# A change to a kernel

A Trainium2 kernel in raw Bass. Each change is traced through the code before it is run; then its result is given, and at the end why.

## The inputs

From the reference program:

~~~python
D_MODEL = 1024
BATCH = 1
SEQ = 512
DEPTH = 2
DEC_BATCH = 8
DEC_SEQ = 8
PAST_LEN = 1024
PAGE_SIZE = 128
N_MIXERS = 2
N_ATTN_LAYERS = (DEPTH + 1) // 2
N_RWKV_LAYERS = DEPTH // 2
HEAD_DIM = 64
N_HEADS = D_MODEL // HEAD_DIM
N_KV_HEADS = 4
GROUP = N_HEADS // N_KV_HEADS
WINDOW = 128
BLOCK = WINDOW
N_BUCKETS = 32
MAX_DISTANCE = 128
RWKV_HEAD = 64
RWKV_HEADS = D_MODEL // RWKV_HEAD
LORA_DECAY = 64
LORA_AAA = 64
LORA_MV = 32
LORA_GATE = 160
GN_EPS = 64e-5
D_FF = -(-8 * D_MODEL // (3 * 256)) * 256
ALPHA = (2 * DEPTH) ** 0.25
BETA = (8 * DEPTH) ** -0.25
LN_EPS = 1e-5
kernel_name = 'hybrid_swa_sink_rwkv7_deepnorm_step'
~~~

The reference program's inputs, by name, type and shape:

~~~text
x_prompt: float32 [1, 512, 1024]
x_sample: float32 [8, 8, 1024]
cache_win_k: float32 [1, 8, 128, 4, 64]
cache_win_v: float32 [1, 8, 128, 4, 64]
state_shift: float32 [1, 8, 1024]
state_wkv: float32 [1, 8, 16, 64, 64]
rel_bias: float32 [32, 16]
ln_g: float32 [2, 2, 1024]
ln_b: float32 [2, 2, 1024]
attn_w_qkv: float32 [1, 1024, 1536]
attn_b_qkv: float32 [1, 1536]
attn_w_o: float32 [1, 1024, 1024]
attn_b_o: float32 [1, 1024]
attn_sinks: float32 [1, 16]
rwkv_mix: float32 [1, 6, 1024]
rwkv_w_rkv: float32 [1, 3, 1024, 1024]
rwkv_w0: float32 [1, 1024]
rwkv_w1: float32 [1, 1024, 64]
rwkv_w2: float32 [1, 64, 1024]
rwkv_a0: float32 [1, 1024]
rwkv_a1: float32 [1, 1024, 64]
rwkv_a2: float32 [1, 64, 1024]
rwkv_v0: float32 [0, 1024]
rwkv_v1: float32 [0, 1024, 32]
rwkv_v2: float32 [0, 32, 1024]
rwkv_g1: float32 [1, 1024, 160]
rwkv_g2: float32 [1, 160, 1024]
rwkv_k_k: float32 [1, 1024]
rwkv_k_a: float32 [1, 1024]
rwkv_r_k: float32 [1, 16, 64]
rwkv_ln_w: float32 [1, 1024]
rwkv_ln_b: float32 [1, 1024]
rwkv_w_o: float32 [1, 1024, 1024]
ffn_w_gu: float32 [2, 1024, 5632]
ffn_w_down: float32 [2, 2816, 1024]
~~~

## The kernel

This version passes the check below. Parts that the changes do not touch are left out, as marked.

~~~python
from contextlib import ExitStack
import numpy as np
import concourse.bass as bass
from concourse import mybir
from concourse.alu_op_type import AluOpType as ALU
F32 = mybir.dt.float32
F32R = mybir.dt.float32r
ACT = mybir.ActivationFunctionType
AX_X = mybir.AxisListType.X
P = 128
D = 1024
KB = D // P
SEQ = 512
DB, DT = 8, 8
NS = DB * DT
T = SEQ + NS
TH = T // 2
HEADS = 16
KV = 4
GROUP = HEADS // KV
HD = 64
WIN = 128
NBUCKET = 32
FF = 2816
FB = FF // P
QKV = (HEADS + 2 * KV) * HD
QB = QKV // P
KEYS = WIN + DT
CH = 64
NCH = SEQ // CH
PADP = NCH * (CH + 1)
PADT = PADP + DB * (DT + 1)
NPAIR = HEADS // 2
LEVELS = 6
L_DECAY, L_AAA, L_GATE = 64, 64, 160
ALPHA = 4 ** 0.25
KAPPA = float(np.exp(-0.5))
NEG = -1e30
TOEP = 384
(R_LNG, R_LNB, R_BQ, R_BKV, R_BO, R_MIX, R_W0, R_A0, R_KK, R_KA, R_RK, R_GW, R_GB, R_SHIFT) = (
    0, 4, 8, 9, 10, 11, 17, 18, 19, 20, 21, 22, 23, 24)
NROW = 32
def constant_layout():
    sizes = [("ident", P), ("ident2", HD), ("bdones", P), ("mean", P), ("strict_p", P), ("incl_p", HD),
             ("strict_s", P), ("incl_s", HD), ("levels", LEVELS * P), ("level0", HD), ("seqmask", DB), ("headmask", 2),
             ("eps", 2), ("reset", PADT)]
    at, out = 0, {}
    for name, n in sizes:
        out[name] = (at, at + n)
        at += n
    return out, at
def t5_bucket(d):
    exact = NBUCKET // 2
    df = np.maximum(d, 1).astype(np.float32)
    large = exact + (np.log(df / np.float32(exact)) / np.float32(np.log(WIN / exact))
                     * np.float32(NBUCKET - exact)).astype(np.int32)
    return np.where(d < exact, d, np.minimum(large, NBUCKET - 1))
def constants():
    cols, width = constant_layout()
    c = np.zeros((P, width), np.float32)
    def put(name, a):
        lo, hi = cols[name]
        c[:a.shape[0], lo:hi] = a.reshape(a.shape[0], -1)
# ... lines 64 to 84 left out
    put("eps", np.tile([1e-5, 64e-5], (P, 1)))
# ... lines 86 to 88 left out
    put("reset", np.tile(reset, (P, 1)))
    return c
def bucket_table():
    onehot = np.zeros((NBUCKET + 1, TOEP), np.float32)
    for y in range(TOEP):
        d = 2 * WIN - 1 - y
        onehot[t5_bucket(np.array(d)) if 0 <= d < WIN else NBUCKET, y] = 1
    return onehot
def build_program(nc, ins, outs, scratch):
    cols, width = constant_layout()
    ctx = ExitStack()
    with ctx:
        def sb(name, shape, dt=F32):
            return ctx.enter_context(nc.sbuf_tensor(name, shape, dt))
        def sem(name):
            return ctx.enter_context(nc.semaphore(name))
        def region(*tensors):
            with ExitStack() as scope:
                return [scope.enter_context(nc.sbuf_tensor(n, s, d)) for n, s, d in tensors]
        cst = sb("cst", [P, width])
        def const(name):
            lo, hi = cols[name]
            return cst[:, lo:hi]
# ... lines 112 to 117 left out
        KMAX = FB // 2
# ... lines 119 to 127 left out
        kk, bb, cc, zr, zbd, bbd, kbd, vbd, btm, ktm, vtm, vtc, lzb, lzk = region(*wkv1)
        x, raw, wh, wl, xh, xl, lnw = [ctx.enter_context(nc.sbuf_tensor(n, s, d)) for n, s, d in dense]
# ... lines 130 to 139 left out
            ("cv", [P, DB, KV * HD], F32), ("ckT", [P, 2, DB, KEYS], F32), ("qs", [P, 2, DB, GROUP * DT], F32), ("stat", [P, 2, 5, 8], F32))
        hh, hl = region(("hh", [P, FB, T], F32R), ("hl", [P, FB, T], F32R))
        gbuf, hbuf = lnw[:, 0:2, :], lnw[:, 2:4, :]
        yout, = region(("yout", [P, 5, D], F32))
        rr, kx, vv, sg = [ctx.enter_context(nc.sbuf_tensor(n, s, F32)) for n, s in (
            ("rr", [P, KB, T]), ("kx", [P, KB, T]), ("vv", [P, KB, T]), ("sg", [P, 2, T]))]
        xx, mf, mt, twa, wa2, shc, sho = region(
            ("xx", [P, KB, T], F32), ("mf", [P, 2, T], F32), ("mt", [P, 2, T], F32), ("twa", [P, T], F32),
            ("wa2", [P, D], F32), ("shc", [P, KB, 9], F32), ("sho", [9, D], F32))
        g2a, g2b, fin = region(("g2a", [P, D], F32), ("g2b", [L_GATE - P, D], F32), ("fin", [P, 6, T], F32))
        lrb, lrk, ef, pc, kt, stat_out = [ctx.enter_context(nc.sbuf_tensor(n, s, F32)) for n, s in (
            ("lrb", [P, NPAIR, CH]), ("lrk", [P, NPAIR, CH]), ("ef", [P, 3, KB, CH]), ("pc", [P, NPAIR, DB]), ("kt", [P, NPAIR, CH]), ("stat_out", [P, NPAIR, HD]))]
        spc = bb[:, :, 0:SEQ].rearrange("p a (b k) -> p a b k", b=DB)
        lm, xc, xtb, yc, ybd, S_c, sbd = region(
            ("lm", [P, NPAIR, P], F32), ("xc", [P, 2, 2, NP2, CH], F32), ("xtb", [P, NPAIR, 2, CH], F32),
            ("yc", [P, NPAIR, CH], F32), ("ybd", [P, NPAIR, 2, CH], F32), ("S_c", [P, NPAIR, HD], F32),
            ("sbd", [P, NPAIR, 2, HD], F32))
        n0bd, s0bd, dpc = region(("n0bd", [P, 2, DB, 2, HD], F32), ("s0bd", [P, 2, DB, P], F32),
                                 ("dpc", [P, 2, DB, HD], F32))
# ... lines 159 to 161 left out
        def bkm(p, which):
            return n0bd[:, p % 2, :, which, :]
        ps = ctx.enter_context(nc.psum_tensor("ps", [P, 8, 512], F32))
        halves = [(0, 0), (1, TH)]
        top, low = slice(0, HD), slice(HD, P)
        def two(ap):
            return ap.rearrange("p a (h n) -> p (a h) n", h=2)
        def acc(a):
            return ps[:, 2 * a:2 * a + 2, 0:TH]
        def col(row, j):
            return prm[:, j, row:row + 1]
        class Phase:
            def __init__(self, name, slabs, kblocks, dmas=1):
                self.name, self.slabs, self.kb, self.dmas = name, slabs, kblocks, dmas
                self.ffn_up, self.ffn_down = name.startswith("gu"), name.startswith("dn")
        PH = {p.name: p for p in (
# ... lines 178 to 182 left out
        for ph in order:
# ... lines 184 to 191 left out
        def after(name):
            return order[[p.name for p in order].index(name) + 1]
# ... lines 194 to 202 left out
        op_hi = sem("op_hi")
        op_ready = sem("op_ready")
        stored = sem("stored")
        sems = {}
        def ev(name):
            if name not in sems:
                sems[name] = sem(name)
            return sems[name]
        KV_STORES = 16 * (2 + 2 * DB)
        STATE_STORES = 16 * (2 + 2 * NPAIR)
        outs_stored = [0]
        OP = {"x0": 0, "f0": 1, "r": 2, "k": 3, "v": 4, "z": 5, "f1": 6}
        block = ctx.enter_context(nc.Block())
        @block.sync
        def _(sp):
# ... lines 218 to 227 left out
            for at, count, src in rows:
                sp.dma_start(prow[at:at + count, :], src).then_inc(ev("p_in"), 16)
            for G in range(2):
                sp.dma_start(prow[R_BQ:R_BQ + 1, G * 512:(G + 1) * 512].rearrange("p (i h d) -> p i h d", i=GROUP, h=2),
                             ins["attn_b_qkv"][:, G * 512:(G + 1) * 512].rearrange("a (h i d) -> a i h d", h=2, i=GROUP)
                             ).then_inc(ev("p_in"), 16)
            sp.dma_start(prow[R_BKV:R_BKV + 1, 0:512], ins["attn_b_qkv"][:, D:QKV]).then_inc(ev("p_in"), 16)
            sp.dma_start(relb[0:NBUCKET, :], ins["rel_bias"]).then_inc(ev("b_in"), 16)
            sp.dma_start(onehot[:], ins["onehot"]).then_inc(ev("b_in"), 16)
            sp.dma_start(sink[:], bass.AP(tensor=ins["attn_sinks"].tensor, offset=0, ap=[[0, P], [1, HEADS]])).then_inc(ev("s_in"), 16)
            sp.dma_start(sink_s[:], bass.AP(tensor=ins["attn_sinks"].tensor, offset=0, ap=[[1, HEADS], [0, DT], [1, 1]])
                         ).then_inc(ev("s_in"), 16)
            sp.dma_start(ck[:], ins["cache_win_k"].rearrange("a b w h d -> w (a b) (h d)")).then_inc(ev("cache_in"), 16)
            sp.dma_start(cv[:], ins["cache_win_v"].rearrange("a b w h d -> w (a b) (h d)")).then_inc(ev("cache_in"), 16)
            wq = ins["attn_w_qkv"].rearrange("a (k p) n -> p (a k) n", p=P)
            for G in range(2):
                heads = wq[:, :, G * 512:(G + 1) * 512].rearrange("p k (h i d) -> p k h (i d)", h=2, i=GROUP)
                with nc.sync.Fori(0, 2) as i:
                    for s in range(2):
                        sp.wait_ge(raw_free, 2 * i + (4 * G + s + 1))
                        for h in range(2):
                            sp.dma_start(raw[:, s, 0:KB, h * HD:(h + 1) * HD],
                                         heads[:, :, h, bass.ds((2 * i + s) * HD, HD)]).then_inc(raw_in[s], 16)
            with nc.sync.Fori(0, 2) as i:
                for s in range(2):
                    sp.wait_ge(raw_free, 2 * i + (KB + s + 1))
                    for h in range(2):
                        sp.dma_start(raw[:, s, 0:KB, h * HD:(h + 1) * HD],
                                     wq[:, :, bass.ds((2 * i + s) * P + (D + h * HD), HD)]).then_inc(raw_in[s], 16)
            wo = ins["attn_w_o"].rearrange("a (G h i d) n -> h d (a G) i n", G=2, h=2, i=GROUP)
            with nc.sync.Fori(0, KB // 2) as i:
                for s in range(2):
                    sp.wait_ge(raw_free, 2 * i + (PH["wo"].n0 + s + 1))
                    for h in range(2):
                        for G in range(2):
                            sp.dma_start(raw[h * HD:(h + 1) * HD, s, G * GROUP:(G + 1) * GROUP, :],
                                         wo[h, :, G, :, bass.ds((2 * i + s) * P, P)]).then_inc(raw_in[s], 16)
            def ffn(up, down, layer):
                wgu = ins["ffn_w_gu"][layer].rearrange("(k p) (u n) -> u p k n", p=P, u=2)
                with nc.sync.Fori(0, FB) as i:
                    for s in range(2):
                        sp.wait_ge(raw_free, 2 * i + (up.n0 + s + 1))
                        sp.dma_start(raw[:, s, 0:KB, :], wgu[s, :, :, bass.ds(i * P, P)]).then_inc(raw_in[s], 16)
                wd = ins["ffn_w_down"][layer].rearrange("(u k p) n -> u p k n", p=P, u=2)
                with nc.sync.Fori(0, KB) as i:
                    for s in range(2):
                        sp.wait_ge(raw_free, 2 * i + (down.n0 + s + 1))
                        sp.dma_start(raw[:, s, :, :], wd[s, :, :, bass.ds(i * P, P)]).then_inc(raw_in[s], 16)
            ffn(PH["gu0"], PH["dn0"], 0)
            def square(ph, w):
                v = w.rearrange("(k p) n -> p k n", p=P)
                with nc.sync.Fori(0, KB // 2) as i:
                    for s in range(2):
                        sp.wait_ge(raw_free, 2 * i + (ph.n0 + s + 1))
                        sp.dma_start(raw[:, s, 0:KB, :], v[:, :, bass.ds((2 * i + s) * P, P)]).then_inc(raw_in[s], 16)
            for name, c in (("r", 0), ("k", 1), ("v", 2)):
                square(PH[name], ins["rwkv_w_rkv"][0, c])
            sp.wait_ge(ev("state_kept"), STATE_STORES)
            square(PH["ro"], ins["rwkv_w_o"][0])
            ffn(PH["gu1"], PH["dn1"], 1)
        @block.gpsimd
        def _(pool):
            nc.gpsimd.memset(prow[:], 0.0).then_inc(ev("row_zero"), 1)
            nc.gpsimd.memset(relb[:], NEG).then_inc(ev("row_zero"), 1)
            for at, free in enumerate((raw_free, wslot_free, acc_free, gate_free, up_free, hid_hi)):
                nc.gpsimd.memset(credit[:, at:at + 1], 0.0).then_inc(free, 2)
            def split_low(ph):
                with nc.gpsimd.Fori(0, ph.slabs // 2) as i:
                    for s in range(2):
                        pool.wait_ge(hi_done, 2 * i + (ph.n0 + s + 1))
                        nc.gpsimd.tensor_tensor(wl[:, s, 0:ph.kb, :], raw[:, s, 0:ph.kb, :],
                                                wh[:, s, 0:ph.kb, :].bitcast(F32), ALU.subtract).then_inc(raw_free, 1)
            for name in ("qkv", "wo", "gu0", "dn0", "r", "k", "v"):
                split_low(PH[name])
            pool.wait_ge(ev("prep"), KB)
            pool.wait_ge(ev("shift_kept"), 32)
            for t in (ybd, xtb, bbd):
                nc.gpsimd.memset(t[:], 0.0)
            nc.gpsimd.memset(zbd[:], 0.0).then_inc(ev("sup"), 2)
            nc.gpsimd.memset(S_c[:], 0.0).then_inc(ev("c_kv"), 1)
            for g in range(2):
                nc.gpsimd.memset(sbd[:, g * NP2:(g + 1) * NP2], 0.0).then_inc(ev(f"sbd{g}"), 1)
            nc.gpsimd.memset(pc[:], 0.0).then_inc(ev("wkv_zero"), 1)
            def chunk(c, sample):
                tok = bass.ds(c * CH, CH)
                pool.wait_ge(ev("c_exp"), c + 1)
                pool.wait_ge(ev("sup"), 2 * c + 2)
                own = const("headmask").unsqueeze(1).unsqueeze(3).to_broadcast([P, NPAIR, 2, CH])
                nc.gpsimd.tensor_tensor(kt[:], kx[:, :, tok], ef[:, 2], ALU.mult).then_inc(ev("kt"), 1)
                nc.gpsimd.tensor_tensor(vbd[:], vv[:, :, tok].unsqueeze(2).to_broadcast([P, NPAIR, 2, CH]), own, ALU.mult)
                pool.wait_ge(ev("kt"), c + 1)
                nc.gpsimd.tensor_tensor(kbd[:], kt[:].unsqueeze(2).to_broadcast([P, NPAIR, 2, CH]), own, ALU.mult
                                        ).then_inc(ev("c_kv"), 1)
                for level in range(3 if sample else LEVELS):
                    for g in range(2):
                        if level == 0:
                            pool.wait_ge(ev("gram_b"), 2 * c + (g + 1))
                        else:
                            pool.wait_ge(ev(f"y{g}"), c * LEVELS + level)
                        pr = slice(g * NP2, (g + 1) * NP2)
                        nc.gpsimd.tensor_tensor(
                            lm[:, pr, :], lzb[:, pr].rearrange("p a h t -> p a (h t)"),
                            const("levels")[:, level * P:(level + 1) * P].unsqueeze(1).to_broadcast([P, NP2, P]),
                            ALU.mult).then_inc(ev(f"lm{g}"), 1)
            with nc.gpsimd.Fori(0, NCH) as c:
                chunk(c, False)
            pool.wait_ge(ev("state_out"), 1)
            nc.gpsimd.memset(n0bd[:], 0.0).then_inc(ev("n0_zero"), 1)
            pool.wait_ge(ev("s0_done"), 4)
            nc.gpsimd.memset(ybd[:], 0.0)
            nc.gpsimd.memset(xtb[:], 0.0).then_inc(ev("wkv_zero"), 1)
            chunk(NCH, True)
            for name in ("ro", "gu1", "dn1"):
                split_low(PH[name])
        @block.tensor
        def _(pe):
            mm = nc.tensor.matmul
            ident = const("ident")
            def slab(a, s, kb, high, low_, k0, first, last):
                for k in range(kb):
                    for w, o in ((wh, high), (wh, low_), (wl, high)):
                        for b, t0 in halves:
                            out = mm(ps[:, 2 * a + b, 0:TH], w[:, s, k, :], o[:, k0 + k, t0:t0 + TH],
                                     start=(first and k == 0 and w is wh and o is high),
                                     stop=(last and k == kb - 1 and w is wl))
                out.then_inc(wslot_free, 1)
            def product(name, high, low_):
                ph = PH[name]
                with nc.tensor.Fori(0, ph.slabs // 2) as i:
                    for s in range(2):
                        pe.wait_ge(raw_free, 2 * i + (ph.n0 + s + 3))
                        pe.wait_ge(acc_free, 2 * i + (ph.m0 + s + 1))
                        slab(s, s, ph.kb, high, low_, 0, True, True)
            def operand(name):
                pe.wait_ge(op_ready, KB * (OP[name] + 1))
            def ffn(i_ffn):
                up, down = PH[f"gu{i_ffn}"], PH[f"dn{i_ffn}"]
                operand(f"f{i_ffn}")
                with nc.tensor.Fori(0, FB // 2) as i:
                    for q in range(2):
                        for s, free in ((0, gate_free), (1, up_free)):
                            pe.wait_ge(raw_free, 4 * i + (up.n0 + 2 * q + s + 3))
                            pe.wait_ge(free, 2 * i + (up.g0 + q + 1))
                            slab(2 * q + s, s, KB, xh, xl, 0, True, True)
                pe.wait_ge(hid_lo, FB * (i_ffn + 1))
                with nc.tensor.Fori(0, KB // 2) as i:
                    for q in range(2):
                        pe.wait_ge(acc_free, 2 * i + (down.m0 + q + 1))
                        for s in range(2):
                            pe.wait_ge(raw_free, 4 * i + (down.n0 + 2 * q + s + 3))
                            slab(q, s, KMAX, hh, hl, s * KMAX, s == 0, s == 1)
            def norm(i_ln, ph):
                pe.wait_ge(acc_free, ph.m1 + 2)
                for j in range(KB):
                    for b, t0 in halves:
                        out = mm(ps[:, 4 + b, 0:TH], const("mean"), x[:, j, t0:t0 + TH], start=(j == 0), stop=(j == KB - 1))
                out.then_inc(ev("ln_mean"), 1)
                for j in range(KB):
                    pe.wait_ge(ev("ln_sq"), KB * i_ln + j + 1)
                    for b, t0 in halves:
                        out = mm(ps[:, 6 + b, 0:TH], const("mean"), lnw[:, 3 + j % 2, t0:t0 + TH], start=(j == 0), stop=(j == KB - 1))
                    out.then_inc(ev("ln_sum"), 1)
# ... lines 390 to 423 left out
            U = len(units)
            pe.wait_ge(ev("tok_taken"), 1)
            for t in range(U + 2):
                if t < U:
                    qb, g = units[t]
                    W = WIN if qb == 0 else 2 * WIN
# ... lines 430 to 437 left out
                if 1 <= t <= U:
# ... lines 439 to 443 left out
                    for kb in range(nkb):
                        for i in range(GROUP):
                            W = nkb * WIN
# ... lines 447 to 499 left out
            def lora_in(step, products):
                for k in range(KB):
                    pe.wait_ge(ev("mf"), KB * step + k + 1)
                    for w, part, bank in products:
                        for b, t0 in halves:
                            out = mm(ps[part, bank + b, 0:TH], w(k), mf[:, k % 2, t0:t0 + TH], start=(k == 0), stop=(k == KB - 1))
                    out.then_inc(ev("mf_used"), 1)
# ... lines 507 to 659 left out
            pe.wait_ge(ev("s0_done"), 4)
            chunk(NCH, True)
            for p in range(NPAIR):
                pe.wait_ge(ev("bkm"), p + 1)
                if p >= 2:
                    pe.wait_ge(ev("sst"), p - 1)
                o = ps[:, 6 + p % 2, :].rearrange("p (b k) -> p b k", b=DB)
                mm(o, sabd[:, p].rearrange("p h v -> p (h v)"), bkm(p, 0), start=True, stop=False)
                mm(o, vtm[:, p, :], bkm(p, 1), start=False, stop=True).then_inc(ev("sst_mm"), 1)
            for j in range(KB):
                pe.wait_ge(ev("f_rk"), j + 1)
                for b, t0 in halves:
                    mm(ps[:, b, 0:TH], const("bdones"), fin[:, 0, t0:t0 + TH], start=True, stop=True)
                for b, t0 in halves:
                    out = mm(ps[:, 2 + b, 0:TH], const("bdones"), kk[:, j, t0:t0 + TH], start=True, stop=True)
                out.then_inc(ev("f_sums"), 1)
                if j == 0:
                    pe.wait_ge(ev("g2_in"), 32)
                for b, t0 in halves:
                    mm(ps[:, 6 + b, 0:TH], g2a[:, j * P:(j + 1) * P], sg[:, 0, t0:t0 + TH], start=True, stop=False)
                    out = mm(ps[:, 6 + b, 0:TH], g2b[:, j * P:(j + 1) * P], sg[0:L_GATE - P, 1, t0:t0 + TH], start=False, stop=True)
                out.then_inc(ev("f_gate"), 1)
                pe.wait_ge(ev("f_sq"), j + 1)
                for b, t0 in halves:
                    out = mm(ps[:, 4 + b, 0:TH], const("bdones"), fin[:, 2, t0:t0 + TH], start=True, stop=True)
                out.then_inc(ev("f_var"), 1)
                pe.wait_ge(op_ready, KB * OP["z"] + j + 1)
            operand("z")
            product("ro", xh, xl)
            norm(2, PH["ro"])
            ffn(1)
            norm(3, PH["dn1"])
            for t in range(5):
                n_ = P if t < 4 else NS
                if t == 0:
                    pe.wait_ge(ev("ln_x"), 4 * KB)
# ... lines 696 to 702 left out
        def _(act):
            A = nc.scalar.activation
            def split_high(ph, t, s):
                act.wait_ge(raw_in[s], ph.r0 + 16 * ph.dmas * (t // 2 + 1) if isinstance(t, int)
                            else (t - s) * (8 * ph.dmas) + (ph.r0 + 16 * ph.dmas))
                act.wait_ge(wslot_free, t + (ph.n0 + 1))
                nc.scalar.copy(wh[:, s, 0:ph.kb, :], raw[:, s, 0:ph.kb, :]).then_inc(hi_done, 1)
            def high_ahead(ph, t, s, last):
                if last:
                    if ph.name in ("v", "dn1"):
                        return
                    split_high(after(ph.name), s, s)
                else:
                    split_high(ph, t + 2, s)
            def product(name, take=None):
                ph = PH[name]
                rounds = ph.slabs // 2
                def body(i, last):
                    for s in range(2):
                        high_ahead(ph, 2 * i + s, s, last)
                        if take:
                            act.wait_ge(wslot_free, 2 * i + (ph.n0 + s + 3))
                            take(2 * i + s, s)
                with nc.scalar.Fori(0, rounds - 1) as i:
                    body(i, False)
                body(rounds - 1, True)
            def ffn(i_ffn):
                up = PH[f"gu{i_ffn}"]
                def body(i, last):
                    for q in range(2):
                        for s in range(2):
                            high_ahead(up, 4 * i + 2 * q + s, s, last and q == 1)
                            if s == 0:
                                act.wait_ge(wslot_free, 4 * i + (up.n0 + 2 * q + 3))
                                act.wait_ge(up_free, 2 * i + (up.g0 + q + 1))
                                A(gbuf[:, q, :].rearrange("p (h n) -> p h n", h=2), acc(2 * q), ACT.Silu).then_inc(gate_free, 1)
                        act.wait_ge(up_free, 2 * i + (up.g0 + q + 3))
                        A(hh[:, bass.ds(2 * i + q, 1), :], hbuf[:, q:q + 1, :], ACT.Copy).then_inc(hid_hi, 1)
                with nc.scalar.Fori(0, FB // 2 - 1) as i:
                    body(i, False)
                body(FB // 2 - 1, True)
                product(f"dn{i_ffn}")
            def scale_x(i, bias=None):
                if bias is None:
                    nc.scalar.mul(x[:], x[:], ALPHA).then_inc(ev("x_scaled"), 1)
                else:
                    for j in range(KB):
                        out = A(x[:, j, :], x[:, j, :], ACT.Identity, bias=col(bias, j), scale=ALPHA)
                    out.then_inc(ev("x_scaled"), 1)
            def norm(i_ln, ph, gain, shift_row):
                act.wait_ge(acc_free, ph.m1 + 2)
                for j in range(KB):
                    if i_ln or j >= 2:
                        act.wait_ge(ev("ln_sum"), KB * i_ln + j - 1 if j >= 2 else KB * i_ln)
                    A(lnw[:, 3 + j % 2, :], x[:, j, :], ACT.Square).then_inc(ev("ln_sq"), 1)
                act.wait_ge(ev("ln_var"), i_ln + 1)
                A(lnw[:, 1, :], lnw[:, 1, :], ACT.Sqrt, bias=const("eps")[:, 0:1]).then_inc(ev("ln_sd"), 1)
                for j in range(KB):
                    act.wait_ge(ev("ln_hat"), KB * i_ln + j + 1)
                    A(x[:, j, :], x[:, j, :], ACT.Identity, bias=col(shift_row, j), scale=col(gain, j)).then_inc(ev("ln_x"), 1)
                    if i_ln in (0, 2):
                        act.wait_ge(ev("ln_x"), KB * i_ln + j + 1)
                        A(xh[:, j, :], x[:, j, :], ACT.Copy).then_inc(op_hi, 1)
# ... lines 766 to 806 left out
            U = 4 * KV
# ... lines 808 to 852 left out
            def mixed_high(step):
                for j in range(KB):
                    act.wait_ge(ev("mt"), KB * step + j + 1)
                    A(xh[:, j, :], mt[:, j % 2, :], ACT.Copy).then_inc(op_hi, 1)
            def take_into(dst):
                def take(blk, s):
                    A(two(dst[:, bass.ds(blk, 1), :]), acc(s), ACT.Copy).then_inc(acc_free, 1)
                return take
# ... lines 861 to 921 left out
            def chunk(c, sample):
                levels = 3 if sample else LEVELS
                for dst, name, bank, taken in ((btm, "tb", 4, "tok_b"), (ktm, "tk", 6, "tok_k"), (vtm, "tv", 0, "tok_v")):
                    for g in range(2):
                        act.wait_ge(ev(name), 2 * c + (g + 1))
                        pr = slice(g * NP2, (g + 1) * NP2)
                        bk = ps[:, bank + g, :].rearrange("p (a n) -> p a n", a=NP2)
                        if name == "tv":
                            A(vtc[top, pr, :], bk[top, :, 0:HD], ACT.Copy)
                            A(vtc[low, pr, :], bk[low, :, HD:P], ACT.Copy)
                        A(dst[:, pr, :], bk, ACT.Copy).then_inc(ev(taken), 1)
                for level in range(levels):
                    if level >= 1:
                        for g in range(2):
                            act.wait_ge(ev(f"y{g}"), c * LEVELS + level + 1)
                            A(yc[:, g * NP2:(g + 1) * NP2, :], ps[:, 4 + g, 0:256].rearrange("p (a n) -> p a n", a=NP2),
                              ACT.Copy).then_inc(ev(f"yc{g}"), 1)
                    for g in range(2):
                        act.wait_ge(ev(f"xup{g}"), c * LEVELS + level + 1)
                        pr = slice(g * NP2, (g + 1) * NP2)
                        A(xtb[top, pr, 0, :], xc[top, g, 1], ACT.Copy)
                        A(xtb[low, pr, 1, :], xc[low, g, 1], ACT.Copy).then_inc(ev(f"xtb{g}"), 1)
                if sample:
                    return
                for g in range(2):
                    act.wait_ge(ev("sup"), 2 * c + (g + 3))
                    pr = slice(g * NP2, (g + 1) * NP2)
                    A(sbd[top, pr, 0, :], S_c[top, pr, :], ACT.Copy)
                    A(sbd[low, pr, 1, :], S_c[low, pr, :], ACT.Copy).then_inc(ev(f"sbd{g}"), 1)
            act.wait_ge(ev("prep"), KB)
            with nc.scalar.Fori(0, NCH) as c:
# ... lines 953 to 955 left out
            act.wait_ge(ev("state_mm"), 1)
            A(stat_out[:], ps[:, 0, :].rearrange("p (a n) -> p a n", a=NPAIR), ACT.Copy).then_inc(ev("state_out"), 1)
            act.wait_ge(ev("state_out"), 1)
            for h, part in ((0, top), (1, low)):
                act.dma_start(outs["pw"].rearrange("a b (p h) v k -> h v (a b p) k", h=2)[h], stat_out[part]).then_inc(ev("state_kept"), 16)
            act.wait_ge(ev("n0_zero"), 1)
            for q in range(4):
# ... lines 963 to 974 left out
                act.wait_ge(ev("zs_taken"), q + 1)
                A(spc[:, 2 * q:2 * q + 2], ps[:, 2:4, :].rearrange("p a (b n) -> p a b n", b=DB), ACT.Copy).then_inc(ev("s0_done"), 1)
            act.wait_ge(ev("wkv_zero"), 2)
            chunk(NCH, True)
            for p in range(NPAIR):
                act.wait_ge(ev("sst"), p + 1)
                for h, part in ((0, top), (1, low)):
                    act.dma_start(outs["sw"][0, :, 2 * p + h].rearrange("b v k -> v b k"), spc[part, p]).then_inc(ev("state_kept"), 16)
            act.wait_ge(ev("state_kept"), STATE_STORES)
            act.dma_start(g2a[:], ins["rwkv_g2"][0, 0:P]).then_inc(ev("g2_in"), 16)
            act.dma_start(g2b[:], ins["rwkv_g2"][0, P:L_GATE]).then_inc(ev("g2_in"), 16)
            for j in range(KB):
                act.wait_ge(ev("f_dev"), j + 1)
                A(fin[:, 2, :], fin[:, 1, :], ACT.Square).then_inc(ev("f_sq"), 1)
                act.wait_ge(ev("f_var"), j + 1)
                A(fin[:, 4, :].rearrange("p (h n) -> p h n", h=2), ps[:, 4:6, 0:TH], ACT.Sqrt, bias=const("eps")[:, 1:2],
                  scale=1.0 / HD).then_inc(ev("f_sd"), 1)
                act.wait_ge(ev("f_hat"), j + 1)
                A(fin[:, 3, :], fin[:, 3, :], ACT.Identity, bias=col(R_GB, j), scale=col(R_GW, j)).then_inc(ev("f_aff"), 1)
                act.wait_ge(ev("f_z"), j + 1)
                A(xh[:, j, :], fin[:, 3, :], ACT.Copy).then_inc(op_hi, 1)
            act.wait_ge(op_ready, KB * (OP["z"] + 1))
            act.dma_start(x[:], scratch["x"]).then_inc(ev("x_moved"), 16)
            act.wait_ge(ev("x_moved"), 32)
            scale_x(2)
            for s in range(2):
                split_high(PH["ro"], s, s)
            product("ro")
            norm(2, PH["ro"], R_LNG + 2, R_LNB + 2)
            act.wait_ge(op_ready, KB * (OP["f1"] + 1))
            scale_x(3)
            ffn(1)
            norm(3, PH["dn1"], R_LNG + 3, R_LNB + 3)
            for t in range(5):
                n_ = P if t < 4 else NS
                act.wait_ge(ev("y_mm"), t + 1)
                A(yout[0:n_, t, :].rearrange("p (a n) -> p a n", a=2), ps[0:n_, 2 * (t % 2):2 * (t % 2) + 2, :], ACT.Copy).then_inc(ev("y_taken"), 1)
                act.wait_ge(ev("y_taken"), t + 1)
                dst = outs["yp"][0, t * P:(t + 1) * P, :] if t < 4 else outs["ys"].rearrange("b t d -> (b t) d")
# ... lines 1014 to 1017 left out
        def _(dve):
            V = nc.vector
            dv = sem("dv")
            steps = [0]
            def link(ins_):
                steps[0] += 1
                ins_.then_inc(dv, 1)
                dve.wait_ge(dv, steps[0])
            def split_low(j):
                V.tensor_tensor(xl[:, j, :], x[:, j, :], xh[:, j, :].bitcast(F32), ALU.subtract).then_inc(op_ready, 1)
            def add_blocks(ph, i_x):
                per = 2 if ph.ffn_down else 1
                dve.wait_ge(ev("x_scaled"), i_x)
                with V.Fori(0, KB // 2) as i:
                    for a in range(2):
                        dve.wait_ge(wslot_free, i * (2 * per) + (ph.n0 + per * (a + 1) + 2))
                        blk = two(x[:, bass.ds(2 * i + a, 1), :])
                        V.tensor_tensor(blk, blk, acc(a), ALU.add).then_inc(acc_free, 1)
            def norm(i_ln):
                mean, var, tmp = lnw[:, 0, :], lnw[:, 1, :], lnw[:, 2, :]
                dve.wait_ge(ev("ln_mean"), i_ln + 1)
                link(V.tensor_copy(mean.rearrange("p (h n) -> p h n", h=2), ps[:, 4:6, 0:TH]))
                link(V.tensor_tensor(tmp, mean, mean, ALU.mult))
                dve.wait_ge(ev("ln_sum"), KB * (i_ln + 1))
                V.tensor_tensor(var.rearrange("p (h n) -> p h n", h=2), ps[:, 6:8, 0:TH],
                                tmp.rearrange("p (h n) -> p h n", h=2), ALU.subtract).then_inc(ev("ln_var"), 1)
                dve.wait_ge(ev("ln_sd"), i_ln + 1)
                link(V.reciprocal(tmp, var))
                for j in range(KB):
                    link(V.tensor_tensor(x[:, j, :], x[:, j, :], mean, ALU.subtract))
                    V.tensor_tensor(x[:, j, :], x[:, j, :], tmp, ALU.mult).then_inc(ev("ln_hat"), 1)
                    if i_ln in (0, 2) and j >= 1:
                        dve.wait_ge(op_hi, KB * OP["f0" if i_ln == 0 else "f1"] + j)
                        split_low(j - 1)
                if i_ln in (0, 2):
                    dve.wait_ge(op_hi, KB * (OP["f0" if i_ln == 0 else "f1"] + 1))
                    split_low(KB - 1)
            def take_state(p):
                dve.wait_ge(ev("sst_mm"), p + 1)
                V.tensor_tensor(spc[:, p], spc[:, p], ps[:, 6 + p % 2, :].rearrange("p (b k) -> p b k", b=DB), ALU.add
                                ).then_inc(ev("sst"), 1)
            def ffn(i_ffn):
                up = PH[f"gu{i_ffn}"]
                with V.Fori(0, FB // 2) as i:
                    for q in range(2):
                        dve.wait_ge(wslot_free, 4 * i + (up.n0 + 2 * q + 4))
                        dve.wait_ge(gate_free, 2 * i + (up.g0 + q + 3))
                        dve.wait_ge(hid_hi, 2 * i + (up.g0 + q + 1))
                        V.tensor_tensor(hbuf[:, q, :].rearrange("p (h n) -> p h n", h=2),
                                        gbuf[:, q, :].rearrange("p (h n) -> p h n", h=2), acc(2 * q + 1), ALU.mult
                                        ).then_inc(up_free, 1)
                        dve.wait_ge(up_free, 2 * i + (up.g0 + q + 3))
                        dve.wait_ge(hid_hi, 2 * i + (up.g0 + q + 3))
                        V.tensor_tensor(hl[:, bass.ds(2 * i + q, 1), :], hbuf[:, q:q + 1, :],
                                        hh[:, bass.ds(2 * i + q, 1), :].bitcast(F32), ALU.subtract).then_inc(hid_lo, 1)
                add_blocks(PH[f"dn{i_ffn}"], 2 * i_ffn + 2)
# ... lines 1074 to 1096 left out
            U = len(units)
# ... lines 1098 to 1190 left out
            def mix_plain(step, c):
                for j in range(KB):
                    if step or j >= 2:
                        dve.wait_ge(ev("mf_used"), KB * step + j - 1)
                    V.scalar_tensor_tensor(mf[:, j % 2, :], xx[:, j, :], col(R_MIX + c, j), x[:, j, :], ALU.mult, ALU.add
                                           ).then_inc(ev("mf"), 1)
# ... lines 1197 to 1222 left out
            CHAIN = [sem("zr_done"), sem("bd_done")]
# ... lines 1224 to 1341 left out
                for which, src in ((0, btm), (1, ktm)):
                    for h, part in ((0, top), (1, low)):
                        out = V.tensor_tensor(bkm(p, which)[part], src[part, p, h * HD:(h + 1) * HD].unsqueeze(1).to_broadcast([HD, DB, HD]),
                                              const("seqmask")[part].unsqueeze(2).to_broadcast([HD, DB, HD]), ALU.mult)
                out.then_inc(ev("bkm"), 1)
                if p >= 1:
                    take_state(p - 1)
            take_state(NPAIR - 1)
            dve.wait_ge(ev("state_kept"), STATE_STORES)
            for j in range(KB):
                V.scalar_tensor_tensor(fin[:, 0, :], rr[:, j, :], col(R_RK, j), kx[:, j, :], ALU.mult, ALU.mult
                                       ).then_inc(ev("f_rk"), 1)
                dve.wait_ge(ev("f_sums"), j + 1)
                h2 = lambda k: fin[:, k, :].rearrange("p (h n) -> p h n", h=2)
                V.scalar_tensor_tensor(h2(1), ps[:, 2:4, 0:TH], -1.0 / HD, kk[:, j, :].rearrange("p (h n) -> p h n", h=2),
                                       ALU.mult, ALU.add).then_inc(ev("f_dev"), 1)
                V.tensor_tensor(h2(5), ps[:, 0:2, 0:TH], vv[:, j, :].rearrange("p (h n) -> p h n", h=2), ALU.mult)
                dve.wait_ge(ev("f_sd"), j + 1)
                link(V.reciprocal(fin[:, 4, :], fin[:, 4, :]))
                V.tensor_tensor(fin[:, 3, :], fin[:, 1, :], fin[:, 4, :], ALU.mult).then_inc(ev("f_hat"), 1)
                dve.wait_ge(ev("f_aff"), j + 1)
                link(V.tensor_tensor(fin[:, 3, :], fin[:, 3, :], fin[:, 5, :], ALU.add))
                dve.wait_ge(ev("f_gate"), j + 1)
                V.tensor_tensor(h2(3), ps[:, 6:8, 0:TH], h2(3), ALU.mult).then_inc(ev("f_z"), 1)
                dve.wait_ge(op_hi, KB * OP["z"] + j + 1)
                dve.wait_ge(ev("f_z"), j + 1)
                V.tensor_tensor(xl[:, j, :], fin[:, 3, :], xh[:, j, :].bitcast(F32), ALU.subtract).then_inc(op_ready, 1)
                dve.wait_ge(op_ready, KB * OP["z"] + j + 1)
            add_blocks(PH["ro"], 3)
            norm(2)
            ffn(1)
            norm(3)
OUTPUTS = [("yp", (1, SEQ, D)), ("ys", (DB, DT, D)), ("pk", (1, 1, WIN, KV, HD)), ("pv", (1, 1, WIN, KV, HD)),
           ("ps", (1, 1, D)), ("pw", (1, 1, HEADS, HD, HD)), ("sk", (1, DB, WIN, KV, HD)), ("sv", (1, DB, WIN, KV, HD)),
           ("ss", (1, DB, D)), ("sw", (1, DB, HEADS, HD, HD))]
INPUTS = ["x_prompt", "x_sample", "cache_win_k", "cache_win_v", "state_shift", "state_wkv", "rel_bias", "ln_g", "ln_b",
          "attn_w_qkv", "attn_b_qkv", "attn_w_o", "attn_b_o", "attn_sinks", "rwkv_mix", "rwkv_w_rkv", "rwkv_w0",
          "rwkv_w1", "rwkv_w2", "rwkv_a0", "rwkv_a1", "rwkv_a2", "rwkv_g1", "rwkv_g2", "rwkv_k_k", "rwkv_k_a",
          "rwkv_r_k", "rwkv_ln_w", "rwkv_ln_b", "rwkv_w_o", "ffn_w_gu", "ffn_w_down"]
def kernel(**inputs):
# ... lines 1382 to 1384 left out
    arrays, ins = {}, {}
    for name in INPUTS:
        arrays["in_" + name] = np.ascontiguousarray(inputs[name])
        ins[name] = nc.dram_tensor("in_" + name, inputs[name].shape, F32, kind="ExternalInput").ap()
    arrays["in_constants"] = constants()
    ins["constants"] = nc.dram_tensor("in_constants", arrays["in_constants"].shape, F32, kind="ExternalInput").ap()
    arrays["in_onehot"] = bucket_table()
    ins["onehot"] = nc.dram_tensor("in_onehot", arrays["in_onehot"].shape, F32, kind="ExternalInput").ap()
    outs = {name: nc.dram_tensor("out_" + name, shape, F32, kind="ExternalOutput").ap() for name, shape in OUTPUTS}
    scratch = {"table": nc.dram_tensor("table", (HEADS, TOEP), F32, kind="Internal").ap(),
               "spread": nc.dram_tensor("spread", (HEADS, P, TOEP), F32, kind="Internal").ap(),
               "x": nc.dram_tensor("x_kept", (P, KB, T), F32, kind="Internal").ap()}
# ... lines 1397 to 1400 left out
~~~

## The check

Each version is built for the chip and then run in the instruction-level simulator with its race detector on. The run must end, and the outputs must be finite and agree with the reference within bounds. A version can fail by a data race, a semaphore race, a deadlock, NaN or inf, wrong values, a read of memory that it has not written, or a refusal by the build. The simulator fills memory that was never written with NaN and refuses most reads of bytes that still belong to an earlier tile.

## Change 1, to the kernel above

~~~diff
--- before.py
+++ after.py
@@ -146,7 +146,9 @@
         xx, mf, mt, twa, wa2, shc, sho = region(
             ("xx", [P, KB, T], F32), ("mf", [P, 2, T], F32), ("mt", [P, 2, T], F32), ("twa", [P, T], F32),
             ("wa2", [P, D], F32), ("shc", [P, KB, 9], F32), ("sho", [9, D], F32))
-        g2a, g2b, fin = region(("g2a", [P, D], F32), ("g2b", [L_GATE - P, D], F32), ("fin", [P, 6, T], F32))
+        g2a, g2b, f_rk, f_dev, f_sq, f_sd, f_bon, f_gt = region(
+            ("g2a", [P, D], F32), ("g2b", [L_GATE - P, D], F32), ("f_rk", [P, 2, T], F32), ("f_dev", [P, 3, T], F32),
+            ("f_sq", [P, 2, T], F32), ("f_sd", [P, 2, T], F32), ("f_bon", [P, 3, T], F32), ("f_gt", [P, 2, T], F32))
         lrb, lrk, ef, pc, kt, stat_out = [ctx.enter_context(nc.sbuf_tensor(n, s, F32)) for n, s in (
             ("lrb", [P, NPAIR, CH]), ("lrk", [P, NPAIR, CH]), ("ef", [P, 3, KB, CH]), ("pc", [P, NPAIR, DB]), ("kt", [P, NPAIR, CH]), ("stat_out", [P, NPAIR, HD]))]
         spc = bb[:, :, 0:SEQ].rearrange("p a (b k) -> p a b k", b=DB)
@@ -274,16 +276,23 @@
                         sp.wait_ge(raw_free, 2 * i + (down.n0 + s + 1))
                         sp.dma_start(raw[:, s, :, :], wd[s, :, :, bass.ds(i * P, P)]).then_inc(raw_in[s], 16)
             ffn(PH["gu0"], PH["dn0"], 0)
-            def square(ph, w):
+            def square(ph, w, x_back=False):
                 v = w.rearrange("(k p) n -> p k n", p=P)
-                with nc.sync.Fori(0, KB // 2) as i:
+                def two_slabs(i):
                     for s in range(2):
                         sp.wait_ge(raw_free, 2 * i + (ph.n0 + s + 1))
                         sp.dma_start(raw[:, s, 0:KB, :], v[:, :, bass.ds((2 * i + s) * P, P)]).then_inc(raw_in[s], 16)
+                if x_back:
+                    two_slabs(0)
+                    for j in range(KB):
+                        sp.wait_ge(ev("bon"), j + 1)
+                        sp.dma_start(x[:, j, :], scratch["x"][:, j, :]).then_inc(ev("x_moved"), 16)
+                with nc.sync.Fori(int(x_back), KB // 2) as i:
+                    two_slabs(i)
             for name, c in (("r", 0), ("k", 1), ("v", 2)):
                 square(PH[name], ins["rwkv_w_rkv"][0, c])
             sp.wait_ge(ev("state_kept"), STATE_STORES)
-            square(PH["ro"], ins["rwkv_w_o"][0])
+            square(PH["ro"], ins["rwkv_w_o"][0], x_back=True)
             ffn(PH["gu1"], PH["dn1"], 1)
         @block.gpsimd
         def _(pool):
@@ -337,6 +346,15 @@
             nc.gpsimd.memset(ybd[:], 0.0)
             nc.gpsimd.memset(xtb[:], 0.0).then_inc(ev("wkv_zero"), 1)
             chunk(NCH, True)
+            for t in range(KB + 1):
+                if t < KB:
+                    pool.wait_ge(ev("affine"), t + 1)
+                    nc.gpsimd.tensor_tensor(f_dev[:, t % 3, :], f_dev[:, t % 3, :], f_bon[:, t % 3, :], ALU.add
+                                            ).then_inc(ev("bonused"), 1)
+                if t >= 1:
+                    pool.wait_ge(op_hi, KB * OP["z"] + t)
+                    nc.gpsimd.tensor_tensor(xl[:, t - 1, :], f_dev[:, (t - 1) % 3, :], xh[:, t - 1, :].bitcast(F32), ALU.subtract
+                                            ).then_inc(op_ready, 1)
             for name in ("ro", "gu1", "dn1"):
                 split_low(PH[name])
         @block.tensor
@@ -666,24 +684,29 @@
                 o = ps[:, 6 + p % 2, :].rearrange("p (b k) -> p b k", b=DB)
                 mm(o, sabd[:, p].rearrange("p h v -> p (h v)"), bkm(p, 0), start=True, stop=False)
                 mm(o, vtm[:, p, :], bkm(p, 1), start=False, stop=True).then_inc(ev("sst_mm"), 1)
-            for j in range(KB):
-                pe.wait_ge(ev("f_rk"), j + 1)
-                for b, t0 in halves:
-                    mm(ps[:, b, 0:TH], const("bdones"), fin[:, 0, t0:t0 + TH], start=True, stop=True)
-                for b, t0 in halves:
-                    out = mm(ps[:, 2 + b, 0:TH], const("bdones"), kk[:, j, t0:t0 + TH], start=True, stop=True)
-                out.then_inc(ev("f_sums"), 1)
-                if j == 0:
-                    pe.wait_ge(ev("g2_in"), 32)
-                for b, t0 in halves:
-                    mm(ps[:, 6 + b, 0:TH], g2a[:, j * P:(j + 1) * P], sg[:, 0, t0:t0 + TH], start=True, stop=False)
-                    out = mm(ps[:, 6 + b, 0:TH], g2b[:, j * P:(j + 1) * P], sg[0:L_GATE - P, 1, t0:t0 + TH], start=False, stop=True)
-                out.then_inc(ev("f_gate"), 1)
-                pe.wait_ge(ev("f_sq"), j + 1)
-                for b, t0 in halves:
-                    out = mm(ps[:, 4 + b, 0:TH], const("bdones"), fin[:, 2, t0:t0 + TH], start=True, stop=True)
-                out.then_inc(ev("f_var"), 1)
-                pe.wait_ge(op_ready, KB * OP["z"] + j + 1)
+            pe.wait_ge(ev("g2_in"), 32)
+            for t in range(KB + 1):
+                if t < KB:
+                    pe.wait_ge(ev("rk"), t + 1)
+                    if t >= 1:
+                        pe.wait_ge(ev("bon"), t)
+                    for src, bank in ((f_rk[:, t % 2], 0), (kk[:, t], 2)):
+                        for b, t0 in halves:
+                            out = mm(ps[:, bank + b, 0:TH], const("bdones"), src[:, t0:t0 + TH], start=True, stop=True)
+                    out.then_inc(ev("f_sums"), 1)
+                    if t >= 1:
+                        pe.wait_ge(ev("gate"), t)
+                    for b, t0 in halves:
+                        mm(ps[:, 6 + b, 0:TH], g2a[:, t * P:(t + 1) * P], sg[:, 0, t0:t0 + TH], start=True, stop=False)
+                        out = mm(ps[:, 6 + b, 0:TH], g2b[:, t * P:(t + 1) * P], sg[0:L_GATE - P, 1, t0:t0 + TH], start=False, stop=True)
+                    out.then_inc(ev("gate_mm"), 1)
+                if t >= 1:
+                    pe.wait_ge(ev("dev_sq"), t)
+                    if t >= 2:
+                        pe.wait_ge(ev("sd"), t - 1)
+                    for b, t0 in halves:
+                        out = mm(ps[:, 4 + b, 0:TH], const("bdones"), f_sq[:, (t - 1) % 2, t0:t0 + TH], start=True, stop=True)
+                    out.then_inc(ev("var_mm"), 1)
             operand("z")
             product("ro", xh, xl)
             norm(2, PH["ro"])
@@ -983,22 +1006,32 @@
             act.wait_ge(ev("state_kept"), STATE_STORES)
             act.dma_start(g2a[:], ins["rwkv_g2"][0, 0:P]).then_inc(ev("g2_in"), 16)
             act.dma_start(g2b[:], ins["rwkv_g2"][0, P:L_GATE]).then_inc(ev("g2_in"), 16)
-            for j in range(KB):
-                act.wait_ge(ev("f_dev"), j + 1)
-                A(fin[:, 2, :], fin[:, 1, :], ACT.Square).then_inc(ev("f_sq"), 1)
-                act.wait_ge(ev("f_var"), j + 1)
-                A(fin[:, 4, :].rearrange("p (h n) -> p h n", h=2), ps[:, 4:6, 0:TH], ACT.Sqrt, bias=const("eps")[:, 1:2],
-                  scale=1.0 / HD).then_inc(ev("f_sd"), 1)
-                act.wait_ge(ev("f_hat"), j + 1)
-                A(fin[:, 3, :], fin[:, 3, :], ACT.Identity, bias=col(R_GB, j), scale=col(R_GW, j)).then_inc(ev("f_aff"), 1)
-                act.wait_ge(ev("f_z"), j + 1)
-                A(xh[:, j, :], fin[:, 3, :], ACT.Copy).then_inc(op_hi, 1)
-            act.wait_ge(op_ready, KB * (OP["z"] + 1))
-            act.dma_start(x[:], scratch["x"]).then_inc(ev("x_moved"), 16)
-            act.wait_ge(ev("x_moved"), 32)
-            scale_x(2)
             for s in range(2):
                 split_high(PH["ro"], s, s)
+            h2 = lambda ap: ap.rearrange("p (h n) -> p h n", h=2)
+            for t in range(KB + 2):
+                if t < KB:
+                    act.wait_ge(ev("dev"), t + 1)
+                    if t >= 2:
+                        act.wait_ge(ev("var_mm"), t - 1)
+                    A(f_sq[:, t % 2, :], f_dev[:, t % 3, :], ACT.Square).then_inc(ev("dev_sq"), 1)
+                    act.wait_ge(ev("gate_mm"), t + 1)
+                    if t >= 2:
+                        act.wait_ge(ev("z"), t - 1)
+                    A(h2(f_gt[:, t % 2, :]), ps[:, 6:8, 0:TH], ACT.Copy).then_inc(ev("gate"), 1)
+                    act.wait_ge(ev("var_mm"), t + 1)
+                    if t >= 2:
+                        act.wait_ge(ev("hat"), t - 1)
+                    A(h2(f_sd[:, t % 2, :]), ps[:, 4:6, 0:TH], ACT.Sqrt, bias=const("eps")[:, 1:2], scale=1.0 / HD).then_inc(ev("sd"), 1)
+                if 1 <= t <= KB:
+                    act.wait_ge(ev("hat"), t)
+                    o = f_dev[:, (t - 1) % 3, :]
+                    A(o, o, ACT.Identity, bias=col(R_GB, t - 1), scale=col(R_GW, t - 1)).then_inc(ev("affine"), 1)
+                if t >= 2:
+                    act.wait_ge(ev("z"), t - 1)
+                    A(xh[:, t - 2, :], f_dev[:, (t - 2) % 3, :], ACT.Copy).then_inc(op_hi, 1)
+            act.wait_ge(ev("x_moved"), 16 * (KB + 1))
+            scale_x(2)
             product("ro")
             norm(2, PH["ro"], R_LNG + 2, R_LNB + 2)
             act.wait_ge(op_ready, KB * (OP["f1"] + 1))
@@ -1348,25 +1381,29 @@
                     take_state(p - 1)
             take_state(NPAIR - 1)
             dve.wait_ge(ev("state_kept"), STATE_STORES)
-            for j in range(KB):
-                V.scalar_tensor_tensor(fin[:, 0, :], rr[:, j, :], col(R_RK, j), kx[:, j, :], ALU.mult, ALU.mult
-                                       ).then_inc(ev("f_rk"), 1)
-                dve.wait_ge(ev("f_sums"), j + 1)
-                h2 = lambda k: fin[:, k, :].rearrange("p (h n) -> p h n", h=2)
-                V.scalar_tensor_tensor(h2(1), ps[:, 2:4, 0:TH], -1.0 / HD, kk[:, j, :].rearrange("p (h n) -> p h n", h=2),
-                                       ALU.mult, ALU.add).then_inc(ev("f_dev"), 1)
-                V.tensor_tensor(h2(5), ps[:, 0:2, 0:TH], vv[:, j, :].rearrange("p (h n) -> p h n", h=2), ALU.mult)
-                dve.wait_ge(ev("f_sd"), j + 1)
-                link(V.reciprocal(fin[:, 4, :], fin[:, 4, :]))
-                V.tensor_tensor(fin[:, 3, :], fin[:, 1, :], fin[:, 4, :], ALU.mult).then_inc(ev("f_hat"), 1)
-                dve.wait_ge(ev("f_aff"), j + 1)
-                link(V.tensor_tensor(fin[:, 3, :], fin[:, 3, :], fin[:, 5, :], ALU.add))
-                dve.wait_ge(ev("f_gate"), j + 1)
-                V.tensor_tensor(h2(3), ps[:, 6:8, 0:TH], h2(3), ALU.mult).then_inc(ev("f_z"), 1)
-                dve.wait_ge(op_hi, KB * OP["z"] + j + 1)
-                dve.wait_ge(ev("f_z"), j + 1)
-                V.tensor_tensor(xl[:, j, :], fin[:, 3, :], xh[:, j, :].bitcast(F32), ALU.subtract).then_inc(op_ready, 1)
-                dve.wait_ge(op_ready, KB * OP["z"] + j + 1)
+            h2 = lambda ap: ap.rearrange("p (h n) -> p h n", h=2)
+            for t in range(KB + 3):
+                if t < KB:
+                    V.scalar_tensor_tensor(f_rk[:, t % 2, :], rr[:, t, :], col(R_RK, t), kx[:, t, :], ALU.mult, ALU.mult
+                                           ).then_inc(ev("rk"), 1)
+                if 1 <= t <= KB:
+                    u = t - 1
+                    dve.wait_ge(ev("f_sums"), u + 1)
+                    if u >= 3:
+                        dve.wait_ge(op_ready, KB * OP["z"] + u - 2)
+                    V.scalar_tensor_tensor(h2(f_dev[:, u % 3, :]), ps[:, 2:4, 0:TH], -1.0 / HD, h2(kk[:, u, :]), ALU.mult, ALU.add
+                                           ).then_inc(ev("dev"), 1)
+                    V.tensor_tensor(h2(f_bon[:, u % 3, :]), ps[:, 0:2, 0:TH], h2(vv[:, u, :]), ALU.mult).then_inc(ev("bon"), 1)
+                if 2 <= t <= KB + 1:
+                    u = t - 2
+                    dve.wait_ge(ev("sd"), u + 1)
+                    link(V.reciprocal(f_sd[:, u % 2, :], f_sd[:, u % 2, :]))
+                    V.tensor_tensor(f_dev[:, u % 3, :], f_dev[:, u % 3, :], f_sd[:, u % 2, :], ALU.mult).then_inc(ev("hat"), 1)
+                if t >= 3:
+                    u = t - 3
+                    dve.wait_ge(ev("bonused"), u + 1)
+                    dve.wait_ge(ev("gate"), u + 1)
+                    V.tensor_tensor(f_dev[:, u % 3, :], f_dev[:, u % 3, :], f_gt[:, u % 2, :], ALU.mult).then_inc(ev("z"), 1)
             add_blocks(PH["ro"], 3)
             norm(2)
             ffn(1)
~~~

### Trace

1. The hunks, in diff order.
 - Regions: `fin` (6 planes) becomes `f_rk` 2, `f_dev` 3, `f_sq` 2, `f_sd` 2, `f_bon` 3 and `f_gt` 2 planes of T.
 - Sync: `square` gains `x_back`. Two `ro` slabs go out first, then eight loads of `x[:, j, :]`, each after `bon`, then `Fori(1, 4)`.
 - GpSimd: a nine-trip loop does the bonus add and writes `xl`, with `affine`, `bonused`, `op_hi` and `op_ready`.
 - Tensor: a nine-trip loop over banks 0-3 (sums), 6-7 (gate) and 4-5 (variance).
 - Scalar: `split_high(ro)` moves ahead of a ten-trip loop; `x_moved` is now awaited at 16*(KB+1).
 - Vector: an eleven-trip loop writes `rk`, `dev`, `bon`, `hat` and `z`.

2. Space. A plane is 576*4 = 2304 bytes. The region grows from 4096+4096+13824 = 22016 to 8192+14*2304 = 40448. Does it fit? It starts after `rr`, `kx`, `vv` and `sg` (3*18432+4608 = 59904), so it ends 100352 above the end of `lnw`. The `hh`/`hl` region starts at the end of `lnw` and takes 2*22*576*4 = 101376. The new peak is 1024 bytes below one that already builds. This closes by sum.

3. Overlays of the larger region. It now covers the bytes of `lm`, `xc`, `ybd`, `sbd`, `n0bd` and so on. `f_rk` is first written after `dve.wait_ge(ev("state_kept"), STATE_STORES)`. That count needs every `sw` store, hence `sst` 8, hence every `sst_mm`, hence the Tensor chunk work and its producers. The other new planes are written after `rk`. Old readers are finished.

4. Early `split_high(PH["ro"], s, s)` writes `wh` while the tail runs. Dense buffers overlay `wkv1`, so is a live tensor under `wh`? The tail reads only `kk` from `wkv1`. `kk` comes first there and `x` first in the dense list; `kk` must be T wide because `h2(kk[:, u, :])` pairs with TH = 288. The two therefore coincide, 18432 bytes, and `wh` lies beyond. `spc` (in `bb`) is under `raw` and perhaps `wh`, but both Sync and Scalar wait for `STATE_STORES`. The `wkv1` shapes are left out; the printed uses support this.

5. Reloading `x` over `kk`. Load j waits `bon` >= j+1. On Vector, `dev` j reads `kk[:, j]` just before `bon` j; both follow `f_sums` j+1, whose last matmul follows the other reads of `kk[:, t]`. VectorE is strict FIFO and matmuls complete in program order, as the Trainium skill's TensorE page states. Row j is free at its load. Later rows are separate byte ranges, so early loads do not touch them.

6. `x_moved`. The old total 32 was one store plus one load. The new total is 16 + 8*16 = 144 = 16*(KB+1). Only completion of all eight loads reaches it, so partial counts do no harm. `scale_x(2)` follows that wait.

7. Deadlock, first trips.
 - Vector t=0: `rk` 1. Tensor t=0: `f_sums` 1, `gate_mm` 1.
 - Vector t=1: `rk` 2, `dev` 1, `bon` 1. Tensor t=1: `bon` 1 met, `f_sums` 2. Scalar t=0: `dev_sq` 1, `gate` 1. Tensor continues: `gate_mm` 2, `var_mm` 1. Scalar: `sd` 1.
 - Vector t=2: `rk` 3, `dev` 2, `bon` 2, `hat` 1. Scalar t=1: `dev_sq` 2, `gate` 2, then waits `var_mm` 2. Tensor t=2 gives it: `bon` 2, `gate` 2, `dev_sq` 2 and `sd` 1 all hold. Then `sd` 2, `affine` 1, `bonused` 1.
 - Scalar t=2 needs `dev` 3 and `z` 1. Vector t=3 gives `dev` 3 (`f_sums` 3), `hat` 2 (`sd` 2), then `z` 1 (`bonused` 1, `gate` 1). Scalar then emits `gate` 3; Tensor t=3 emits `var_mm` 3; then `sd` 3, `affine` 2, `xh[:,0]`, `op_hi` 41.

8. Middle trip. Vector t=4, u=3 waits `op_ready` >= 40+1. GpSimd t=1 needs `affine` 2 (Scalar t=2) and then `op_hi` 41, both available. In general Vector trip t needs `xl[t-4]`, from Scalar trip t-2, which needs `z` t-3 from Vector trip t-1. The dependence goes backwards, so no cycle forms.

9. Last trips.
 - Vector t=8 needs `f_sums` 8 and `op_ready` 45; `op_hi` 45 comes at Scalar t=6. It yields `dev` 8, `hat` 7 and `z` 6.
 - Scalar t=7 needs `z` 6, and `var_mm` 8 from Tensor t=8 (`dev_sq` 8, `sd` 7).
 - Vector t=9: `hat` 8, `z` 7. Scalar t=8: `affine` 8, `xh[:,6]`.
 - Vector t=10: `z` 8. Scalar t=9: `xh[:,7]`, `op_hi` 48. GpSimd t=8: `op_ready` 48, which `operand("z")` wants.

10. Slot reuse.
 - `f_rk`: Vector t overwrites the row of t-2, after `f_sums` t-1 seen in trip t-1.
 - `f_dev` and `f_bon`: at u, `op_ready` 40+u-2 means `xl[u-3]` is done, the last reader; the bonus add came earlier, and `bonused` was awaited.
 - `f_sq`: `var_mm` t-1. `f_sd`: `hat` t-1. `f_gt`: `z` t-1. Each count names user t-2.

11. PSUM. Banks 0-3 wait `bon` t, whose instruction follows the bank 2-3 read on a FIFO. Banks 6-7 wait `gate` t. Banks 4-5 at index t-1 wait `sd` t-1, which is index t-2. First use: `rk` 1 comes after the last `take_state`, so banks 6 and 7 are evacuated. No GpSimd operand is in PSUM.

12. In-place `f_dev`. Does `hat` wait for Square? `sd` follows Square on Scalar. Affine waits `hat`, GpSimd waits `affine`, `z` waits `bonused`, and the copy waits `z`. GpSimd reads `f_bon` without awaiting `bon`. For u=7 Tensor's `bon` wait is absent too, yet `hat` 8 is a later Vector instruction behind the linked reciprocal, and VectorE is FIFO. It closes there.

13. Slab flow. With `raw_free` holding its initial credit of 2, `two_slabs(0)` asks n0+1 and n0+2, both met after `v`. The `Fori(1, 4)` asks n0+3, freed by GpSimd's `split_low("ro")` after its loop, which needs only `op_hi`. Sync's `bon` waits depend on nothing Sync issues later. GpSimd writing `xl` has the same form as its writes of `wl`.

14. Names. `gate`, `z`, `sd`, `dev` and the other new events share one dictionary; an equal name in an omitted line would break the counts, and no printed line has one. Twelve semaphores are added and nine removed.

15. Nothing found fails. The riskiest access is the reload of `x[:, j, :]` over `kk[:, j]`, closed by `sp.wait_ge(ev("bon"), j + 1)`; next is the early write of `wh`, closed by the wait on `STATE_STORES`. The forecast is a pass, with residual doubt in the omitted shapes and event names.

Verdict before the run: it passes the check (chance of passing: 84 in 100).

### Result

The version passed the check.

## Why change 1 passed

A near version deadlocked:

~~~text
DeadlockException: Deadlock detected!
simulate(): machine quiescent with 48 timeline(s) still parked — deadlock:
  core 0 I-3440: parked on SemWait { wait: SyncWait { sync_type: semaphore, id: 224, ant_name: Some("gate"), wait_mode: sem_ge_imm, wait_value: Some(1), wait_reg: None }, receive_overhead_ns: 29 }
  core 0 I-396: parked on SemWait { wait: SyncWait { sync_type: semaphore, id: 121, ant_name: Some("bon"), wait_mode: sem_ge_imm, wait_value: Some(3), wait_reg: None }, receive_overhead_ns: 0 }
[cut]
~~~

From that version to this one:

~~~diff
--- before.py
+++ after.py
@@ -277,17 +277,21 @@
                         sp.dma_start(raw[:, s, :, :], wd[s, :, :, bass.ds(i * P, P)]).then_inc(raw_in[s], 16)
             ffn(PH["gu0"], PH["dn0"], 0)
-            def square(ph, w):
+            def square(ph, w, x_back=False):
                 v = w.rearrange("(k p) n -> p k n", p=P)
-                with nc.sync.Fori(0, KB // 2) as i:
+                def two_slabs(i):
                     for s in range(2):
                         sp.wait_ge(raw_free, 2 * i + (ph.n0 + s + 1))
                         sp.dma_start(raw[:, s, 0:KB, :], v[:, :, bass.ds((2 * i + s) * P, P)]).then_inc(raw_in[s], 16)
+                if x_back:
+                    two_slabs(0)
+                    for j in range(KB):
+                        sp.wait_ge(ev("bon"), j + 1)
+                        sp.dma_start(x[:, j, :], scratch["x"][:, j, :]).then_inc(ev("x_moved"), 16)
+                with nc.sync.Fori(int(x_back), KB // 2) as i:
+                    two_slabs(i)
             for name, c in (("r", 0), ("k", 1), ("v", 2)):
                 square(PH[name], ins["rwkv_w_rkv"][0, c])
             sp.wait_ge(ev("state_kept"), STATE_STORES)
-            for j in range(KB):
-                sp.wait_ge(ev("bon"), j + 1)
-                sp.dma_start(x[:, j, :], scratch["x"][:, j, :]).then_inc(ev("x_moved"), 16)
-            square(PH["ro"], ins["rwkv_w_o"][0])
+            square(PH["ro"], ins["rwkv_w_o"][0], x_back=True)
             ffn(PH["gu1"], PH["dn1"], 1)
         @block.gpsimd
~~~

The easiest place to break was the start of the tail. Scalar now runs `split_high(PH["ro"], s, s)` before its tail loop, and that call waits on `raw_in[s]`, so it needs Sync's first two `ro` slabs. Sync must also wait for all eight `bon` counts to reload `x`. The line that keeps this sound is `two_slabs(0)` ahead of the `bon` loop: its waits, `raw_free` at n0+1 and n0+2, need only the two initial credits and the slabs up to `v`.

The near version put the `bon` loop before `square`. Vector reaches `bon` 2 in trip t=2, then stops at `dve.wait_ge(ev("sd"), u + 1)`. `sd` 1 comes from Scalar's tail, which is parked in `split_high`. Sync therefore waits for `bon` 3 and never issues the slabs. The message shows that wait, `bon` with value 3. The wait for `gate` 1 is likely Tensor's trip t=1, since Scalar has not written `gate`. Scalar's own park is in the cut part.

The deciding rule comes from the code: Sync is one instruction stream, so a load that another engine needs in order to raise `bon` must come before the `bon` wait.

On a chip. No chip run of this version is shown, and a pass in the simulator leaves that open.

The trace in hindsight. The forecast was right. Step 13 decided it, with "depend on nothing Sync issues later". Steps 7 to 9 start Scalar at t=0 without walking `split_high`'s `raw_in` wait, and step 15 ranks the `x` reload and the `wh` write as riskiest instead of this order.

One false step: step 13, "which needs only `op_hi`"; GpSimd's loop also has `pool.wait_ge(ev("affine"), t + 1)`. The conclusion stands, because `affine` needs no later Sync load.

Steps 2 and 4 rested on left-out layout, and step 14 on left-out event names. The pass settles, for the simulator, the doubts about shapes and names.

To carry over. When a wait on loaded data moves ahead of a pipelined loop, check that the loading queue issues that load before any wait on counts which the loop itself raises.
